# A change to a kernel

A Trainium2 kernel in raw Bass. Each change is traced through the code before it is run; then its result is given, and at the end why.

## The inputs

From the reference program:

~~~python
D_MODEL = 1024
BATCH = 1
SEQ = 256
DEPTH = 2
N_MIXERS = 2
N_A_LAYERS = (DEPTH + 1) // 2
N_B_LAYERS = DEPTH // 2
RMS_EPS = 1e-6
RWKV_HEAD = 64
RWKV_HEADS = D_MODEL // RWKV_HEAD
LORA_DECAY = 64
LORA_AAA = 64
LORA_GATE = 160
RWKV_GN_EPS = 64e-5
N_SHIFT = 6
RET_HEADS = 4
RET_QK = D_MODEL // RET_HEADS
RET_V = 2 * RET_QK
RET_CHUNK = 128
ROPE_BASE = 10000.0
D_FF = 2816
N_EXPERTS = 8
TOP_K = 2
D_FF_EXPERT = 3584
kernel_name = "hybrid_rwkv7_retnet_moe"
_drawn_inputs = setup_inputs
def setup_inputs(seed: int = 0) -> dict:
    key = jax.random.key(seed)
    ks = iter(jax.random.split(key, 48))
    D = D_MODEL
    NA, NB = N_A_LAYERS, N_B_LAYERS
    H, N = RWKV_HEADS, RWKV_HEAD
    def nrm(shape, scale):
        return jax.random.normal(next(ks), shape, jnp.float32) * scale
    def uni(shape, lo, hi):
        return jax.random.uniform(next(ks), shape, jnp.float32, lo, hi)
    inp = {}
    inp["x"] = nrm((BATCH, SEQ, D), 1.0)
    inp["norm_mix"] = 1.0 + nrm((DEPTH, D), 0.02)
    inp["norm_ffn"] = 1.0 + nrm((DEPTH, D), 0.02)
    inp["norm_final"] = 1.0 + nrm((D,), 0.02)
    inp["a_mu"] = uni((NA, N_SHIFT, D), 0.0, 1.0)
    inp["a_wr"] = nrm((NA, D, D), D ** -0.5)
    inp["a_wk"] = nrm((NA, D, D), D ** -0.5)
    inp["a_wv"] = nrm((NA, D, D), D ** -0.5)
    inp["a_wo"] = nrm((NA, D, D), D ** -0.5)
    inp["a_w0"] = uni((NA, D), -6.0, 1.0)
    inp["a_w1"] = nrm((NA, D, LORA_DECAY), D ** -0.5)
    inp["a_w2"] = nrm((NA, LORA_DECAY, D), 0.1 * LORA_DECAY ** -0.5)
    inp["a_a0"] = nrm((NA, D), 0.1)
    inp["a_a1"] = nrm((NA, D, LORA_AAA), D ** -0.5)
    inp["a_a2"] = nrm((NA, LORA_AAA, D), 0.1 * LORA_AAA ** -0.5)
    inp["a_g1"] = nrm((NA, D, LORA_GATE), D ** -0.5)
    inp["a_g2"] = nrm((NA, LORA_GATE, D), LORA_GATE ** -0.5)
    inp["a_kk"] = 0.85 + nrm((NA, D), 0.05)
    inp["a_ka"] = 1.0 + nrm((NA, D), 0.05)
    inp["a_rk"] = nrm((NA, H, N), 0.1)
    inp["a_gn_w"] = 1.0 + nrm((NA, D), 0.02)
    inp["a_gn_b"] = nrm((NA, D), 0.02)
    inp["b_wq"] = nrm((NB, D, RET_HEADS * RET_QK), D ** -0.5)
    inp["b_wk"] = nrm((NB, D, RET_HEADS * RET_QK), D ** -0.5)
    inp["b_wv"] = nrm((NB, D, RET_HEADS * RET_V), D ** -0.5)
    inp["b_wg"] = nrm((NB, D, RET_HEADS * RET_V), D ** -0.5)
    inp["b_wo"] = nrm((NB, RET_HEADS * RET_V, D), (RET_HEADS * RET_V) ** -0.5)
    inp["f_w1"] = nrm((NA, D, D_FF), D ** -0.5)
    inp["f_w3"] = nrm((NA, D, D_FF), D ** -0.5)
    inp["f_w2"] = nrm((NA, D_FF, D), D_FF ** -0.5)
    inp["m_router"] = nrm((NB, D, N_EXPERTS), D ** -0.5)
    inp["m_w1"] = nrm((NB, N_EXPERTS, D, D_FF_EXPERT), D ** -0.5)
    inp["m_w3"] = nrm((NB, N_EXPERTS, D, D_FF_EXPERT), D ** -0.5)
    inp["m_w2"] = nrm((NB, N_EXPERTS, D_FF_EXPERT, D), D_FF_EXPERT ** -0.5)
    return inp
def setup_inputs(seed=0):
    import zlib
    import numpy as np
    out = dict(_drawn_inputs(seed))
    spreads = {}
    factors = {'norm_final': 2.992, 'a_w1': 4.64, 'a_w2': 4.962}
    for name, (base, spread) in spreads.items():
        noise = np.random.default_rng([zlib.crc32(name.encode()), seed]).standard_normal(out[name].shape)
        drawn = base * np.exp(spread * noise) if base else spread * noise
        out[name] = __import__('jax').numpy.asarray(drawn.astype(out[name].dtype))
    for name, factor in factors.items():
        out[name] = (out[name] * factor).astype(out[name].dtype)
    return out
~~~

## The kernel

This version passes the check below. Parts that the changes do not touch are left out, as marked.

~~~python
import math
from contextlib import ExitStack
import numpy as np
import concourse.bass as bass
from concourse import mybir
F32 = mybir.dt.float32
F32R = mybir.dt.float32r
I32 = mybir.dt.int32
ALU = mybir.AluOpType
ACT = mybir.ActivationFunctionType
AX = mybir.AxisListType
P = 128
D = 1024
T = 256
KT = D // P
TT = T // P
EPS = 1e-6
GN_EPS = 64e-5
NH, HN = 16, 64
NP = NH // 2
CH = 64
NC = T // CH
LEVELS = 6
# ... lines 24 to 27 left out
FE = 3584
FJ = FE // 512
# ... lines 30 to 37 stand in the diff
U_W2 = FT
U_Q = U_W2 + FT // 2
# ... lines 40 to 50 left out
C_ID, C_ONE, C_TRI, C_IOTA, C_TIE, C_EIDX = 0, 128, 256, 384, 512, 576
C_COLS = 592
(V_NM0, V_NF0, V_NM1, V_NF1, V_MU, V_W0, V_A0, V_KK, V_KA, V_RK) = (0, 1, 2, 3, 4, 10, 11, 12, 13, 14)
P_ROUTER = 15 * KT
P_COLS = P_ROUTER + KT * NE
Q_BO, Q_MASK, Q_SEL, Q_MU, Q_EYE, Q_LOW0, Q_UP0, Q_LEV = 0, 128, 256, 258, 322, 386, 450, 514
Q_COLS = Q_LEV + (LEVELS - 1) * 64
# ... lines 58 to 75 left out
    for lv in range(LEVELS):
# ... lines 77 to 92 left out
        for m0, c0, n, at in ((0, 0, 256, 0), (128, 128, 128, 256)):
# ... lines 94 to 97 left out
def build(nc, x, consts, qconsts, tabs, params, rows, rstream, pstream, mstream, out):
    ctx = ExitStack()
    with ctx:
        def sb(name, cols, dt=F32):
            return ctx.enter_context(nc.sbuf_tensor(name, [P, cols], dt))
        def sem(name):
            return ctx.enter_context(nc.semaphore(name))
        PAIR_COLS, WORK = PAIRS * 2 * UNIT, 25088
        with nc.sbuf_tensor("mem", [P, RING * UNIT + PAIR_COLS + WORK], F32) as mem:
# ... lines 107 to 109 left out
        with nc.sbuf_tensor("work", [P, WORK], F32) as work:
# ... lines 111 to 116 left out
        route = sb("route", 384)
# ... lines 118 to 120 left out
        ps = ctx.enter_context(nc.psum_tensor("ps", [P, 8, 512], F32))
        def slot(p):
            return mem[:, p * SLOT:(p + 1) * SLOT]
        def r_unit(i):
            return mem[:, i % R_RING * R_UNIT:(i % R_RING + 1) * R_UNIT]
# ... lines 126 to 128 left out
        def pair(i):
            n = i % (M_PAIRS if i >= PRE else PAIRS)
            base, at = (pairs_r, n * 2 * UNIT) if n < PAIRS else (workr, 12288 + (n - PAIRS) * 2 * UNIT)
            return base[:, at:at + UNIT], base[:, at + UNIT:at + 2 * UNIT]
        def vec(v, k):
            return par[:, v * KT + k:v * KT + k + 1]
        hv = h[:, :].rearrange("p (t d) -> p t d", t=TT)
        ident = cst[:, C_ID:C_ID + P]
        ones = cst[:, C_ONE:C_ONE + P]
        def blk(n, count=1):
            return mem[:, 3 * SLOT + n * 2048:3 * SLOT + (n + count) * 2048]
        def fm(a):
            return a.rearrange("p (k t) -> p k t", k=KT)
        uP = mem[:, 3 * SLOT:3 * SLOT + KT * (T + 1)].rearrange("p (k t) -> p k t", k=KT)
        dxT = fm(blk(8))
# ... lines 144 to 150 stand in the diff
        BKh = blk(8, 2).rearrange("p (n c k) -> p n c k", n=NP, c=NC)
        UV = blk(12, 2).rearrange("p (c h v) -> p c h v", c=NC, h=NH)
        gtok = blk(14).rearrange("p (t d) -> p t d", t=TT)
        vtok_r = blk(15).rearrange("p (t d) -> p t d", t=TT)
# ... lines 155 to 159 left out
        sets = []
# ... lines 161 to 166 left out
        qc = mem[:, 2 * SLOT:2 * SLOT + Q_COLS]
        gnw = mem[:, 2 * SLOT + 1280:2 * SLOT + 2304]
        gnb = mem[:, 2 * SLOT + 2304:2 * SLOT + 3328]
        Xst = mem[:, 2 * SLOT + 3328:2 * SLOT + 3840].rearrange("p (n v) -> p n v", n=NP)
# ... lines 171 to 178 stand in the diff
        gsum = small[:, 128:144]
        gvar = small[:, 144:160]
        gsd = small[:, 160:176]
        ss = small[:, 0:16]
        sd = small[:, 16:32]
# ... lines 184 to 187 left out
        sq0 = blk(8).rearrange("p (t d) -> p t d", t=TT)
        xn_ = wk(0, 2048, "t d", t=TT)
# ... lines 190 to 195 stand in the diff
        hTh, hTl = (wk(a, FT * T, "f t", workr, f=FT) for a in (6144, 6144 + FT * T))
        sl = wk(2048, 512, "b t", b=2)
# ... lines 198 to 232 left out
        s_id = sem("consts_loaded")
        s_c = sem("tables_loaded")
        s_q = sem("rwkv_tables_loaded")
# ... lines 236 to 241 left out
        s_rr = sem("routing_root_ready")
        s_dg = sem("root_diagonals_ready")
# ... lines 244 to 249 stand in the diff
        s_dx = sem("token_difference_ready")
# ... lines 251 to 257 stand in the diff
        s_w = [sem(f"weights_{i}") for i in range(RING)]
        s_hi = sem("high_parts_ready")
# ... lines 260 to 271 left out
        s_pj = sem("projection_ready")
        s_pe = sem("projection_stored")
# ... lines 274 to 276 left out
        s_g = sem("cumulated_decay_ready")
        s_BK = sem("BK_ready")
        s_AR = sem("AR_ready")
        s_BKh = sem("BKhat_ready")
        s_z = sem("bonus_products_ready")
        s_uv = sem("V_in_place")
# ... lines 283 to 285 left out
        s_ja = sem("core_stored_by_scalar")
        s_seed = [sem(f"inverse_seeds_ready_{i}") for i in range(2)]
# ... lines 288 to 336 left out
        s_m1 = sem("moe_silu_ready")
        s_ma = sem("moe_act_ready")
# ... lines 339 to 349 stand in the diff
                 ("W", 1, 4), ("S", 1, 0), ("T", 1, 4), ("Y", 0, 0), ("R", 1, 4),
                 ("W", 1, 5), ("Q", 2, 0), ("Q", 2, 1), ("R", 1, 5),
                 ("X", 2, 0), ("Q", 3, 0), ("Q", 3, 1), ("U", 2, 0), ("S", 2, 0),
                 ("X", 3, 0), ("U", 3, 0), ("G", 0, 0), ("Y", 1, 0), ("G", 1, 0)]
# ... lines 354 to 362 stand in the diff
            mine = [j for j in jobs if who in stores[j[0]] and j[0] != "G"]
            count.update({(j, who): n + 1 for n, j in enumerate(mine)})
        def stored(job):
            if job[0] == "G":
                return [(s_ygT, 2 * job[1] + 2)]
            return [(s_ja if who == "a" else s_jd, count[job, who]) for who in stores[job[0]]]
        def made(job):
            return s_job, number[job] + 1
        def jbank(job, half=None):
            s = 2 * slot_of[job]
            if half is None:
                return ps[:, s:s + 2, :].rearrange("p b n -> p (b n)")
            return ps[:, s + half, :]
# ... lines 376 to 408 left out
        def _(sp):
            for t in range(TT):
# ... lines 411 to 444 stand in the diff
                             nil.unsqueeze(1).to_broadcast([P, 2 * (NI + 1), 512])).then_inc(done, 16)
            for c in range(2):
# ... lines 447 to 453 stand in the diff
                if i == 2:
# ... lines 455 to 491 left out
        def _(pool):
            chain = [0]
            def link(ins):
                chain[0] += 1
                ins.then_inc(p_step, 1)
# ... lines 497 to 518 stand in the diff
            v4 = vtok_r.rearrange("p t (h v) -> p (t h) v", h=NH)
            link(nc.gpsimd.tensor_tensor(v4, v4, bon.rearrange("p t h -> p (t h)").unsqueeze(2).to_broadcast(
                [P, TT * NH, HN]), ALU.mult))
            link(nc.gpsimd.tensor_tensor(vtok_r, vtok_r, gnb.unsqueeze(1).to_broadcast([P, TT, D]), ALU.add))
            nc.gpsimd.tensor_tensor(vtok_r, vtok_r, gtok, ALU.mult).then_inc(s_cb, 1)
            nc.gpsimd.tensor_tensor(gtok, gtok, gnw.unsqueeze(1).to_broadcast([P, TT, D]), ALU.mult).then_inc(s_cb, 1)
# ... lines 525 to 549 left out
        def _(a):
# ... lines 551 to 581 left out
            def take(j):
                a.wait_ge(s_pj, j + 1)
                return ps[:, j % 8, :]
            def store(j, dst, q, function=ACT.Copy):
                act_f(dst[:, q * 512:(q + 1) * 512], take(j), function).then_inc(s_pe, 1)
# ... lines 587 to 590 left out
            act_f(lor[64:128, :], b[64:128, 0:T], ACT.Copy).then_inc(s_pe, 1)
            a.wait_ge(s_kkr, 1)
            act_f(sqT, kkT, ACT.Square).then_inc(s_sq, 1)
            act_f(sg1, take(J_G1)[:, 0:T], ACT.Sigmoid).then_inc(s_pe, 1)
            b = take(J_G1 + 1)
            for r in range(4):
                ins = act_f(sg2[32 * r:32 * r + 32, :], b[0:32, 0:T], ACT.Sigmoid)
# ... lines 598 to 603 stand in the diff
                    for i in range(2):
# ... lines 605 to 629 stand in the diff
                        act_f(Xst[0:64].rearrange("p n v -> p (n v)"), jbank(j, 0)[0:64, :], ACT.Copy).then_inc(s_ja, 1)
                    elif kind == "U":
                        act_f(UV[up:up + 64, c, 0::2, :], jbank(j, 0)[up:up + 64, :].rearrange("p (n v) -> p n v", n=NP),
                              ACT.Copy).then_inc(s_ja, 1)
                    elif kind == "Y":
                        act_f(yS[:, c].rearrange("p (n x) v -> p x n v", x=2),
                              jbank(j).rearrange("p (x n v) -> p x n v", x=2, n=NP), ACT.Copy).then_inc(s_ja, 1)
                    elif kind == "G":
                        act_f(ygT[:, 0:4, c * P:(c + 1) * P], jbank(j, 0).rearrange("p (k s) -> p k s", k=4),
                              ACT.Copy).then_inc(s_ygT, 1)
                if number[j] == gn_root_after or j == ("Y", 1, 0):
                    a.wait_ge(s_gv, 1 if number[j] == gn_root_after else 2)
# ... lines 642 to 807 left out
        def _(v):
            chain = [0]
            V = nc.vector
            def link(ins):
                chain[0] += 1
                ins.then_inc(d_step, 1)
                v.wait_ge(d_step, chain[0])
# ... lines 815 to 826 left out
            def quarter_add(n, pos):
# ... lines 828 to 830 left out
                V.tensor_tensor(dst, dst, quarter_bank(n, c, t), ALU.add).then_inc(s_h, 1)
            def mean_square(n):
                v.wait_ge(s_ss, 2 + 4 * n)
                V.scalar_tensor_tensor(out=rstd[:, 2 * n:2 * n + 2], in0=ss4[:, n, 0, :], scalar=EPS, in1=ss4[:, n, 1, :],
                                       op0=ALU.add, op1=ALU.add).then_inc(s_ms, 1)
            def root(n):
                v.wait_ge(s_ms, n + 1)
                v.wait_ge(s_sd, n + 1)
# ... lines 839 to 849 stand in the diff
            v.wait_ge(s_ss, 2)
            V.tensor_scalar(rstd[:, 0:2], ss[:, 0:2], EPS, None, ALU.add).then_inc(s_ms, 1)
# ... lines 852 to 857 left out
            def normed(k):
# ... lines 859 to 865 stand in the diff
            def mixed(n, k):
                v.wait_ge(s_dx, k + 1)
                V.scalar_tensor_tensor(out=mix[n][:, k, :], in0=dxT[:, k, :], scalar=vec(V_MU + n, k),
                                       in1=uP[:, k, 1:T + 1], op0=ALU.mult, op1=ALU.add).then_inc(s_mx[n], 1)
# ... lines 870 to 875 left out
                    mixed(MK, k - 2)
# ... lines 877 to 883 stand in the diff
            for k in range(KT):
                ins = V.tensor_scalar(fm(kkT)[:, k, :], fm(kT)[:, k, :], vec(V_KK, k), None, ALU.mult)
            ins.then_inc(s_kkr, 1)
            v.wait_ge(s_pe, J_SS + 4)
# ... lines 888 to 890 left out
            v.wait_ge(s_pe, J_WA + 7)
            v.wait_ge(s_rs, 1)
            V.tensor_tensor_scan(gT, restart, dT, 0.0, ALU.mult, ALU.add).then_inc(s_g, 1)
            v.wait_ge(s_pe, J_WA + 8)
# ... lines 895 to 901 left out
            for o in range(2):
                for pos, src in ((o, kmT), (1 - o, aT)):
                    V.tensor_tensor(BK[:, :, o::2, pos, :], c4(src)[:, :, o::2, :], c4(giT)[:, :, o::2, :],
                                    ALU.mult).then_inc(s_BK, 1)
# ... lines 906 to 908 left out
            V.tensor_copy(gC.unsqueeze(2), gT.rearrange("p (c t) -> p c t", t=CH)[:, :, CH - 1:CH])
            v.wait_ge(s_pe, J_G + 4)
# ... lines 911 to 926 stand in the diff
                yf = y.rearrange("p h v -> p (h v)")
                tmp = UV[:, 0]
                bc = lambda z: z.unsqueeze(2).to_broadcast([P, NH, HN])
                if step == 0:
                    for done in stored(("Y", t, 0)):
                        v.wait_ge(*done)
# ... lines 933 to 952 left out
            for j in jobs:
                kind, c, n = j
                if "d" in stores[kind] and kind != "S":
                    v.wait_ge(*made(j))
                if kind == "Z":
                    V.tensor_copy(bon.rearrange("p t h -> p (t h)"), jbank(j)[:, 0:32]).then_inc(s_jd, 1)
# ... lines 959 to 962 left out
                elif kind in "MN":
# ... lines 964 to 966 left out
                    else:
                        V.tensor_tensor(s["Rf"], b3, wide(Q_UP0, 16), ALU.mult)
                        V.tensor_tensor(s["Mf"], b3, wide(Q_MU, 16), ALU.mult).then_inc(s_jd, 1)
# ... lines 970 to 975 stand in the diff
                elif kind == "X":
                    V.tensor_copy(Xst[64:128].rearrange("p n v -> p (n v)"), jbank(j, 1)[64:128, :]).then_inc(s_jd, 1)
                elif kind == "U":
                    up = 64 * (1 - c % 2)
                    V.tensor_copy(UV[up:up + 64, c, 1::2, :],
                                  jbank(j, 1)[up:up + 64, :].rearrange("p (n v) -> p n v", n=NP)).then_inc(s_jd, 1)
                elif kind == "S":
                    new, b3 = St[c], jbank(j, 0).rearrange("p (n v) -> p n v", n=NP)
                    if c == 0:
                        v.wait_ge(*made(j))
# ... lines 986 to 1300 left out
        def _(pe):
            owed = []
            def M(*args, **kw):
                ins = nc.tensor.matmul(*args, **kw)
                if owed:
                    ins.then_inc(owed.pop(), 1)
                return ins
# ... lines 1308 to 1326 left out
                if k % 2 == 0:
                    pe.wait_ge(s_uTd, 8 * (n - 1) + k + 2)
# ... lines 1329 to 1335 stand in the diff
                M(dst, left[0], right[1], start=False, stop=False, **kw)
                return M(dst, left[1], right[0], start=False, stop=stop, **kw)
# ... lines 1338 to 1342 left out
            def job(j):
                if j >= 8:
                    pe.wait_ge(s_pe, j - 7)
                return ps[:, j % 8, :]
            def arrived(i):
                pe.wait_ge(s_ra[i % R_RING], 16 * (i // R_RING + 1))
                return r_unit(i)
            banks = [job(J_K + q) for q in range(4)]
            for k in range(KT):
                w = arrived(k)
                pe.wait_ge(s_mx[MK], k + 1)
                for f in range(KT):
                    ins = M(banks[f // 2][:, (f % 2) * T:(f % 2 + 1) * T], w[:, f * P:(f + 1) * P], mix[MK][:, k, :],
                            start=(k == 0 and f % 2 == 0), stop=(k == KT - 1), skip_group_check=True)
                    if k == KT - 1 and f % 2:
                        ins.then_inc(s_pj, 1)
# ... lines 1359 to 1367 stand in the diff
                    pe.wait_ge(s_mx[n], k + 1)
                    ins = M(b[64 * m:64 * m + 64, 0:T], l1[:, k, 64 * m:64 * m + 64], mix[n][:, k, :],
                            start=(k == 0), stop=(k == KT - 1))
            ins.then_inc(s_pj, 1)
            for m in range(2):
                b = job(J_G1 + m)
                for k in range(KT):
                    pe.wait_ge(s_mx[MG], k + 1)
                    ins = M(b[0:32 if m else P, 0:T], l1[:, k, 128 + P * m:256 + 32 * m], mix[MG][:, k, :], start=(k == 0),
                            stop=(k == KT - 1))
                ins.then_inc(s_pj, 1)
            pe.wait_ge(s_sq, 1)
            pe.wait_ge(s_q, 48)
# ... lines 1381 to 1388 stand in the diff
                for i in range(2):
# ... lines 1390 to 1430 stand in the diff
                w = (wo2 if c else slot(0)).rearrange("p (k n) -> p k n", k=KT)
# ... lines 1432 to 1437 left out
            def wait_stored(job):
                for done in stored(job):
                    pe.wait_ge(*done)
            def slot_free(job):
                if before[job]:
                    wait_stored(before[job])
# ... lines 1444 to 1453 left out
            def state_part(job):
                slot_free(job)
                pair_of = [c for c in (2 * job[1], 2 * job[1] + 1) if c]
                wait_stored(("S", pair_of[-1] - 1, 0))
                for p_ in range(NP):
                    for c in pair_of:
                        for x_ in range(2):
# ... lines 1461 to 1468 stand in the diff
                    pe.wait_ge(s_ygT, 2)
                    wait_stored(("X", 3, 0))
                    mixer_output(0)
# ... lines 1472 to 1485 stand in the diff
                    for t in range(TT):
                        for p_ in range(NP):
                            ins = M(jbank(j)[:, 16 * t + 2 * p_:16 * t + 2 * p_ + 2], fm(rT)[:, p_, t * P:(t + 1) * P],
                                    qc[:, Q_SEL:Q_SEL + 2], start=True, stop=True)
                elif kind == "Q":
                    if (c, n) == (0, 0):
                        pe.wait_ge(s_AR, 3)
                    for q in range(4):
                        p_ = 4 * n + q
                        for x_ in range(2):
                            r = rows_of(x_)
# ... lines 1497 to 1502 stand in the diff
                elif kind in "WTR":
                    s = sets[c]
                    if n == 1:
                        pe.wait_ge(s_seed[c], 1)
                    elif kind == "W":
                        wait_stored(("T", c, n - 1))
                    else:
                        wait_stored(("R", c, n - 1))
                    if kind != "W":
                        wait_stored(("W", c, n))
                    left, right = {"W": "MT", "T": "RW", "R": "WR"}[kind]
                    ins = two_chunks(j, lambda i, r, p_: s[left][r, i, p_, :], lambda i, r, p_: s[right][r, i, p_, :])
# ... lines 1515 to 1521 stand in the diff
                                start=(p_ == 0), stop=(c == 0), skip_group_check=True)
                    if c:
                        wait_stored(("S", c - 1, 0))
# ... lines 1525 to 1528 left out
                elif kind == "U":
# ... lines 1530 to 1532 left out
                    wait_stored(("R", c // 2, LEVELS - 1))
# ... lines 1534 to 1546 left out
                elif kind == "Y":
# ... lines 1548 to 1550 left out
                    for hd in range(NH):
                        p_ = hd // 2
                        for i in range(2):
                            o = slice(64 * i, 64 * i + 64)
                            ins = M(jbank(j, hd % 2)[o, p_ * 64:(p_ + 1) * 64], Qm[2 * c + i][:, place(hd), 64:128],
                                    UV[:, 2 * c + i, hd, :], start=(p_ == 0 and c == 0 and i == 0), stop=True,
                                    skip_group_check=True)
# ... lines 1558 to 1572 left out
            for f in range(FT):
# ... lines 1574 to 1579 left out
                for i, k in order:
# ... lines 1581 to 1589 left out
                    ins = M(bank[:, 0:T], w[1][:, k, i, :], uT2[1][:, k, 0, :], start=False, stop=(k == KT - 1),
                            skip_group_check=True)
# ... lines 1592 to 1732 left out
            def router(t, c):
                for k in range(4 * c, 4 * c + 4):
                    ins = M(ps[:, 3, 8 * t:8 * t + 8], uT3[:, k, t * P:(t + 1) * P],
                            par[:, P_ROUTER + 8 * k:P_ROUTER + 8 * k + 8], start=(k == 0 and t == 0), stop=(k == KT - 1),
                            skip_group_check=True)
# ... lines 1738 to 1861 left out
def kernel(**inputs):
# ... lines 1863 to 1873 left out
    first = np.concatenate([g["a_w1"][0], g["a_a1"][0], g["a_g1"][0]], axis=1)
# ... lines 1875 to 1879 left out
    rstream = np.concatenate([lora] + [cols(g[n][0]) for n in ("a_wk", "a_wr", "a_wv", "a_wo")])
# ... lines 1881 to 1910 left out
~~~

## The check

Each version is built for the chip and then run in the instruction-level simulator with its race detector on. The run must end, and the outputs must be finite and agree with the reference within bounds. A version can fail by a data race, a semaphore race, a deadlock, NaN or inf, wrong values, a read of memory that it has not written, or a refusal by the build. The simulator fills memory that was never written with NaN and refuses most reads of bytes that still belong to an earlier tile.

## Change 1, to the kernel above

~~~diff
--- before.py
+++ after.py
@@ -30,8 +30,7 @@
 SLOT = 4096
 R_UNIT = 1024
 R_RING = 8
-R_UNITS = 3 * KT + 6
-L_COLS = KT * 288 + D
+R_UNITS = 3 * KT
 UNIT = 2048
 RING = 6
 PAIRS, M_PAIRS = 3, 6
@@ -144,7 +143,7 @@
         MR, MW, MK, MV, MA, MG = range(6)
         mix = [fm(blk(n)) for n in (3, 13, 12, 2, 10, 11)]
         kT, rT, aT = blk(4), blk(5), blk(6)
-        dT, restart, gT, giT = blk(7), blk(5), blk(11), blk(7)
+        dT, restart, gT, giT = blk(7), blk(13), blk(11), blk(7)
         sqT, kkT, kmT = blk(8), blk(9), blk(10)
         BK = blk(0, 2).rearrange("p (n c x t) -> p n c x t", n=NP, c=NC, x=2)
         BKT = blk(2, 2).rearrange("p (n c k) -> p n c k", n=NP, c=NC)
@@ -171,8 +170,10 @@
         assert Q_COLS <= 1280
         yS = mem[:, SLOT:SLOT + 2048].rearrange("p (t h v) -> p t h v", t=TT, h=NH)
         St = [mem[:, SLOT + 2048 + 512 * i:SLOT + 2560 + 512 * i].rearrange("p (n v) -> p n v", n=NP) for i in range(4)]
-        lora_sb = blk(16)
+        lora_sb = blk(16, 2)
         lor, sg1, sg2 = (lora_sb[:, n * T:(n + 1) * T] for n in range(3))
+        lora1 = blk(14, 2)[:, 0:KT * 288]
+        lora2, gate2a, gate2b = (lora_sb[:, 768 + n * D:768 + (n + 1) * D] for n in range(3))
         wo2 = blk(6, 2)
         gC = small[:, 64:96]
         bon = small[:, 96:128].rearrange("p (t h) -> p t h", t=TT)
@@ -190,6 +191,8 @@
         uT2 = [None] + [wk(a, 4096, "k x t", workr, k=KT, x=2) for a in (17408, 2048)]
         rrow = wk(22528, 256)
         diag = wk(22784, 256, "t s", t=TT)
+        rrow0 = route[:, 0:256]
+        diag0 = lora_sb[:, 3840:4096].rearrange("p (t s) -> p t s", t=TT)
         ss4 = small[:, 192:208].rearrange("p (n c t) -> p n c t", n=4, c=2)
         junks = [None] + [wk(a, 2048, "c t d", c=2, t=TT) for a in (11264, 0, 16384)]
         grow = wk(12288, 1024)
@@ -244,6 +247,9 @@
         s_rb = sem("root_row_ready")
         s_fr = sem("ffn_hidden_scaled")
         s_ra = [sem(f"rwkv_weights_{i}") for i in range(R_RING)]
+        s_l1 = sem("lora_first_loaded")
+        s_l2 = sem("lora_second_loaded")
+        s_l3 = sem("gate_second_loaded")
         s_wo = [sem(f"rwkv_output_weights_{c}") for c in range(2)]
         s_wf = sem("rwkv_output_weights_used")
         s_u = sem("normed_tile_ready")
@@ -251,7 +257,7 @@
         s_pad = sem("normed_pad_zeroed")
         s_mx = [sem(f"mix_{n}_tile_ready") for n in "rwkvag"]
         s_kt = sem("key_tile_projected")
-        s_vt = sem("value_tile_projected")
+        s_rt = sem("receptance_tile_projected")
         s_rs = sem("scan_restarts_ready")
         s_gi = sem("inverse_cumulated_decay_ready")
         s_ge = sem("cumulated_decay_exponentiated")
@@ -339,11 +345,14 @@
         s_ye = sem("expert_output_stored")
         s_fin = sem("final_ready")
         s_out = sem("output_written")
-        J_K, J_T1, J_G1, J_SS, J_WA, J_G, J_V, J_R, J_END = 0, 4, 5, 7, 11, 19, 23, 27, 31
-        jobs = [("M", 0, 0), ("N", 0, 0), ("B", 0, 0), ("B", 1, 0), ("B", 2, 0), ("B", 3, 0), ("Z", 0, 0)]
-        fill = {1: ("M", 1, 0), 2: ("N", 1, 0), 3: ("Q", 0, 0), 4: ("Q", 0, 1), 5: ("Q", 1, 0)}
+        J_K, J_T1, J_G1, J_SS, J_RA, J_WA, J_RB, J_G, J_END = 0, 4, 5, 7, 11, 13, 21, 23, 27
+        jobs = [("V", 0, 0), ("V", 1, 0), ("M", 0, 0), ("N", 0, 0), ("V", 2, 0), ("V", 3, 0)]
+        fill = {1: [("V", 4, 0)], 2: [("M", 1, 0), ("V", 5, 0)], 3: [("N", 1, 0), ("V", 6, 0)],
+                4: [("V", 7, 0), ("Z", 0, 0), ("Q", 0, 0)],
+                5: [("B", 0, 0), ("B", 1, 0), ("B", 2, 0), ("B", 3, 0), ("Q", 0, 1)]}
         for lv in range(1, LEVELS):
-            jobs += [("W", 0, lv), fill[lv]] + [("T", 0, lv)] * (lv < LEVELS - 1) + [("R", 0, lv)]
+            jobs += [("W", 0, lv)] + fill[lv] + [("T", 0, lv)] * (lv < LEVELS - 1) + [("R", 0, lv)]
+        jobs += [("Q", 1, 0)]
         jobs += [("W", 1, 1), ("Q", 1, 1), ("T", 1, 1), ("X", 0, 0), ("R", 1, 1),
                  ("W", 1, 2), ("U", 0, 0), ("T", 1, 2), ("S", 0, 0), ("R", 1, 2),
                  ("W", 1, 3), ("X", 1, 0), ("T", 1, 3), ("U", 1, 0), ("R", 1, 3),
@@ -354,9 +363,9 @@
         number = {j: n for n, j in enumerate(jobs)}
         last_slots = {("U", 2, 0): 0, ("S", 2, 0): 1, ("X", 3, 0): 2, ("U", 3, 0): 3, ("G", 0, 0): 1, ("Y", 1, 0): 0,
                       ("G", 1, 0): 1}
-        slot_of = {j: last_slots[j] if j in last_slots else n % 4 for n, j in enumerate(jobs)}
+        slot_of = {j: last_slots[j] if j in last_slots else (n + 2) % 4 for n, j in enumerate(jobs)}
         before = {j: next((i for i in reversed(jobs[:n]) if slot_of[i] == slot_of[j]), None) for n, j in enumerate(jobs)}
-        stores = {"B": "a", "T": "a", "R": "a", "Y": "a", "M": "d", "N": "d", "Z": "d", "Q": "d", "W": "d", "S": "d",
+        stores = {"V": "a", "B": "a", "T": "a", "R": "a", "Y": "a", "M": "d", "N": "d", "Z": "d", "Q": "d", "W": "d", "S": "d",
                   "X": "ad", "U": "ad", "G": "ad"}
         count = {}
         for who in "ad":
@@ -411,34 +420,23 @@
                 sp.dma_start(hv[:, t, :], x[:, t, :]).then_inc(s_x[t], 16)
             for i in range(R_UNITS):
                 n = i - R_RING
+                if i == KT:
+                    sp.dma_start(lora1, rstream[0, :, 0:KT * 288]).then_inc(s_l1, 16)
+                    sp.dma_start(lora2, rstream[0, :, KT * 288:KT * 288 + D]).then_inc(s_l2, 16)
+                    sp.dma_start(gate2a, rstream[1, :, 0:D]).then_inc(s_l3, 16)
+                    sp.dma_start(gate2b, rstream[1, 0:32, D:2 * D].unsqueeze(0).to_broadcast([4, 32, D])).then_inc(s_l3, 16)
                 if 0 <= n < KT - 1:
                     sp.wait_ge(s_kt, n + 1)
                 elif n == KT - 1:
                     sp.wait_ge(s_pj, J_K + 4)
-                elif KT <= n < KT + 2:
-                    sp.wait_ge(s_pj, J_G1 + 2)
-                elif KT + 2 <= n < KT + 4:
-                    sp.wait_ge(s_pj, J_WA + 8)
-                elif KT + 4 <= n < KT + 6:
-                    sp.wait_ge(s_pj, J_G + 4)
-                elif KT + 6 <= n < 2 * KT + 5:
-                    sp.wait_ge(s_vt, n - KT - 5)
-                elif n == 2 * KT + 5:
-                    sp.wait_ge(s_pj, J_V + 4)
-                if KT <= i < KT + 4:
-                    at = (i - KT) * R_UNIT
-                    n = min(R_UNIT, L_COLS - at)
-                    sp.dma_start(r_unit(i)[:, 0:n], rstream[0, :, at:at + n]).then_inc(s_ra[i % R_RING], 16)
-                elif i == KT + 4:
-                    sp.dma_start(r_unit(i), rstream[1, :, 0:D]).then_inc(s_ra[i % R_RING], 16)
-                elif i == KT + 5:
-                    sp.dma_start(r_unit(i), rstream[1, 0:32, D:2 * D].unsqueeze(0).to_broadcast([4, 32, D])
-                                 ).then_inc(s_ra[i % R_RING], 16)
-                else:
-                    k, w = (i, 2) if i < KT else (i - KT - 6, 6) if i < 2 * KT + 6 else (i - 2 * KT - 6, 4)
-                    sp.dma_start(r_unit(i).rearrange("p (c n) -> p c n", c=2),
-                                 rstream[w:w + 2, :, k * 512:(k + 1) * 512].rearrange("c p n -> p c n")
-                                 ).then_inc(s_ra[i % R_RING], 16)
+                elif KT <= n < 2 * KT - 1:
+                    sp.wait_ge(s_rt, n - KT + 1)
+                elif n == 2 * KT - 1:
+                    sp.wait_ge(s_pj, J_RB + 2)
+                k, w = i % KT, (2, 4, 6)[i // KT]
+                sp.dma_start(r_unit(i).rearrange("p (c n) -> p c n", c=2),
+                             rstream[w:w + 2, :, k * 512:(k + 1) * 512].rearrange("c p n -> p c n")
+                             ).then_inc(s_ra[i % R_RING], 16)
             sp.wait_ge(s_nil, 1)
             for rows_, done in ((sent, s_zero), (back, s_yw)):
                 sp.dma_start(rows_.rearrange("(p i) (b d) -> p (i b) d", p=P, b=2),
@@ -447,7 +445,7 @@
                 if c:
                     sp.wait_ge(*made(("U", 1, 0)))
                 else:
-                    sp.wait_ge(s_pj, J_R + 4)
+                    sp.wait_ge(*made(("V", 7, 0)))
                 sp.dma_start(wo2 if c else slot(0), rstream[8 + c]).then_inc(s_wo[c], 16)
             sp.wait_ge(s_ygT, 4)
             for i in (0, 1, 4, 5, 2, 3):
@@ -497,22 +495,33 @@
                 pool.wait_ge(p_step, chain[0])
             nc.gpsimd.memset(nil, 0.0).then_inc(s_nil, 1)
             nc.gpsimd.memset(uP[:, :, 0:1], 0.0).then_inc(s_pad, 1)
+            pool.wait_ge(s_pj, J_T1 + 1)
             link(nc.gpsimd.memset(restart, 1.0))
             nc.gpsimd.memset(restart.rearrange("p (c t) -> p c t", t=CH)[:, :, 0:1], 0.0).then_inc(s_rs, 1)
-            pool.wait_ge(s_pj, J_T1 + 1)
+            pool.wait_ge(s_g, 1)
             nc.gpsimd.memset(blk(12, 2), 0.0).then_inc(s_pz, 1)
-            pool.wait_ge(s_pe, J_V + 4)
+            pool.wait_ge(s_BK, 4)
+            pool.wait_ge(s_AR, 2)
+            nc.gpsimd.tensor_tensor(BKh[:, :, 0:NC - 1, :], BK.rearrange("p n c x t -> p n c (x t)")[:, :, 0:NC - 1, :],
+                                    gC.rearrange("p (n c) -> p n c", c=NC)[:, :, 0:NC - 1].unsqueeze(3).to_broadcast(
+                                        [P, NP, NC - 1, P]), ALU.mult).then_inc(s_BKh, 1)
             pool.wait_ge(s_pz, 1)
             for c in range(NC):
+                if c % 2 == 0:
+                    for m in range(4):
+                        for done in stored(("V", 2 * c + m, 0)):
+                            pool.wait_ge(*done)
+                if c == 2:
+                    for done in stored(("N", 1, 0)):
+                        pool.wait_ge(*done)
+                    pool.wait_ge(s_q, 48)
+                    seeds, eye = sets[1]["seeds"], qc[:, Q_EYE:Q_EYE + 64]
+                    nc.gpsimd.tensor_tensor(seeds, seeds, eye.unsqueeze(1).to_broadcast([P, 48, 64]),
+                                            ALU.add).then_inc(s_seed[1], 1)
                 r0 = 64 * (c % 2)
                 nc.gpsimd.tensor_copy(UV[r0:r0 + 64, c], vtok_r[r0:r0 + 64, c // 2, :].rearrange(
                     "p (h v) -> p h v", h=NH)).then_inc(s_uv, 1)
                 pool.wait_ge(s_uv, c + 1)
-            for done in stored(("N", 1, 0)):
-                pool.wait_ge(*done)
-            pool.wait_ge(s_q, 48)
-            seeds, eye = sets[1]["seeds"], qc[:, Q_EYE:Q_EYE + 64]
-            nc.gpsimd.tensor_tensor(seeds, seeds, eye.unsqueeze(1).to_broadcast([P, 48, 64]), ALU.add).then_inc(s_seed[1], 1)
             for done in stored(("Z", 0, 0)):
                 pool.wait_ge(*done)
             pool.wait_ge(s_uv, NC)
@@ -598,6 +607,8 @@
             ins.then_inc(s_pe, 1)
             for q in range(4):
                 store(J_SS + q, sqT, q, ACT.Sqrt)
+            for q in range(2):
+                store(J_RA + q, rT, q)
             for q in range(4):
                 for j, dst, v in ((J_WA + 2 * q, dT, V_W0), (J_WA + 2 * q + 1, aT, V_A0)):
                     b = take(j)
@@ -605,25 +616,25 @@
                         k = 2 * q + i
                         ins = act_f(fm(dst)[:, k, :], b[:, i * T:(i + 1) * T], ACT.Sigmoid, bias=vec(v, k))
                     ins.then_inc(s_pe, 1)
-            for q in range(4):
-                b = take(J_G + q)
-                act_f(gtok[:, q % 2, (q // 2) * 512:(q // 2 + 1) * 512], b, ACT.Copy).then_inc(s_pe, 1)
             a.wait_ge(s_g, 1)
             act_f(giT, gT, ACT.Exp, scale=math.exp(-0.5)).then_inc(s_gi, 1)
             a.wait_ge(s_gi, 1)
             act_f(gT, gT, ACT.Exp, scale=-math.exp(-0.5)).then_inc(s_ge, 1)
+            for q in range(2):
+                store(J_RB + q, rT, 2 + q)
             for q in range(4):
-                b = take(J_V + q)
-                act_f(vtok_r[:, q % 2, (q // 2) * 512:(q // 2 + 1) * 512], b, ACT.Copy).then_inc(s_pe, 1)
-            for q in range(4):
-                store(J_R + q, rT, q)
+                b = take(J_G + q)
+                act_f(gtok[:, q % 2, (q // 2) * 512:(q // 2 + 1) * 512], b, ACT.Copy).then_inc(s_pe, 1)
             for j in jobs:
                 kind, c, n = j
                 up = 64 * (1 - c % 2)
                 if "a" in stores[kind]:
                     a.wait_ge(*made(j))
-                    if kind == "B":
-                        act_f(BKT[:, 2 * c:2 * c + 2].rearrange("p n c k -> p (n c k)"), jbank(j), ACT.Copy).then_inc(s_ja, 1)
+                    if kind == "V":
+                        act_f(vtok_r[:, c // 4, c % 4 * T:(c % 4 + 1) * T], jbank(j, 0)[:, 0:T], ACT.Copy).then_inc(s_ja, 1)
+                    elif kind == "B":
+                        act_f(BKT[:, 2 * c:2 * c + 2, 0:NC - 1, :].rearrange("p n c k -> p n (c k)"),
+                              jbank(j).rearrange("p (n s) -> p n s", n=2)[:, :, 0:(NC - 1) * P], ACT.Copy).then_inc(s_ja, 1)
                     elif kind in "TR":
                         act_f(sets[c][kind].rearrange("p c n s -> p (c n s)"), jbank(j), ACT.Copy).then_inc(s_ja, 1)
                     elif kind == "X":
@@ -839,11 +850,11 @@
                 rsqrt(rstd[:, 2 * n:2 * n + 2], sd[:, 2 * n:2 * n + 2], small[:, 184:186])
             def root_diagonals(n):
                 for t in range(TT):
-                    ins = V.tensor_scalar(diag[:, t, :], ident, sd[:, 2 * n + t:2 * n + t + 1], None, ALU.mult)
+                    ins = V.tensor_scalar((diag if n else diag0)[:, t, :], ident, sd[:, 2 * n + t:2 * n + t + 1], None, ALU.mult)
                 ins.then_inc(s_dg, 1)
             def root_row(n):
                 v.wait_ge(s_rb, n + 1)
-                link(V.tensor_copy(rrow, ps[:, 7 if n else 0, 0:T]))
+                link(V.tensor_copy(rrow if n else rrow0, ps[:, 7 if n else 0, 0:T]))
             def split(i):
                 v.wait_ge(s_hi, i + 1)
                 V.tensor_tensor(pair(i)[1], unit(i), pair(i)[0].bitcast(F32), ALU.subtract).then_inc(s_lo, 1)
@@ -859,7 +870,7 @@
                 if k % 2 == 0:
                     v.wait_ge(s_nt, k // 2 + 1)
                 V.scalar_tensor_tensor(out=uP[:, k, 1:T + 1], in0=ps[:, 4 + k // 2, (k % 2) * T:(k % 2 + 1) * T],
-                                       scalar=vec(V_NM0, k), in1=rrow, op0=ALU.mult, op1=ALU.mult).then_inc(s_u, 1)
+                                       scalar=vec(V_NM0, k), in1=rrow0, op0=ALU.mult, op1=ALU.mult).then_inc(s_u, 1)
             def difference(k):
                 v.wait_ge(s_u, k + 1)
                 V.tensor_tensor(dxT[:, k, :], uP[:, k, 0:T], uP[:, k, 1:T + 1], ALU.subtract).then_inc(s_dx, 1)
@@ -877,7 +888,7 @@
             for k in range(KT):
                 mixed(MW, k)
                 mixed(MA, k)
-            for n in (MG, MV, MR):
+            for n in (MG, MR, MV):
                 for k in range(KT):
                     mixed(n, k)
             v.wait_ge(s_pe, J_K + 4)
@@ -911,16 +922,14 @@
             V.scalar_tensor_tensor(out=A3[:, :, 0, 1:CH], in0=c3(kkT)[:, :, 1:CH], scalar=-1.0,
                                    in1=c3(gT)[:, :, 0:CH - 1], op0=ALU.mult, op1=ALU.mult).then_inc(s_AR, 1)
             V.tensor_scalar(A3[:, :, 0, 0:1], c3(kkT)[:, :, 0:1], -1.0, None, ALU.mult).then_inc(s_AR, 1)
-            v.wait_ge(s_pe, J_END)
+            v.wait_ge(s_pe, J_RB + 2)
             V.tensor_tensor(A3[:, :, 1, :], c3(rT), c3(gT), ALU.mult).then_inc(s_AR, 1)
-            v.wait_ge(s_AR, 3)
-            for k in range(KT):
-                ins = V.scalar_tensor_tensor(out=fm(rT)[:, k, :], in0=fm(rT)[:, k, :], scalar=vec(V_RK, k),
-                                             in1=fm(kmT)[:, k, :], op0=ALU.mult, op1=ALU.mult)
-            ins.then_inc(s_z, 1)
-            v.wait_ge(s_BK, 4)
-            V.tensor_tensor(BKh.rearrange("p n c k -> p (n c) k"), BK.rearrange("p n c x t -> p (n c) (x t)"),
-                            gC.unsqueeze(2).to_broadcast([P, 32, P]), ALU.mult).then_inc(s_BKh, 1)
+            def bonus():
+                v.wait_ge(s_AR, 3)
+                for k in range(KT):
+                    ins = V.scalar_tensor_tensor(out=fm(rT)[:, k, :], in0=fm(rT)[:, k, :], scalar=vec(V_RK, k),
+                                                 in1=fm(kmT)[:, k, :], op0=ALU.mult, op1=ALU.mult)
+                ins.then_inc(s_z, 1)
             v.wait_ge(s_q, 48)
             def group_norm(t, step):
                 y = yS[:, t]
@@ -970,6 +979,7 @@
                         if c == 0:
                             v.wait_ge(s_jd, count[j, "d"])
                             V.tensor_tensor(s["seeds"], s["seeds"], wide(Q_EYE, 48), ALU.add).then_inc(s_seed[0], 1)
+                            bonus()
                 elif kind == "W":
                     V.tensor_tensor(sets[c]["Wf"], jbank(j).rearrange("p (x s) -> p x s", s=64),
                                     wide(Q_LEV + 64 * (n - 1), 16), ALU.mult).then_inc(s_jd, 1)
@@ -1329,7 +1339,7 @@
             def root_row(n):
                 pe.wait_ge(s_dg, n + 1)
                 for t in range(TT):
-                    ins = M(ps[:, 7 if n else 0, t * P:(t + 1) * P], ones, diag[:, t, :], start=True, stop=True)
+                    ins = M(ps[:, 7 if n else 0, t * P:(t + 1) * P], ones, (diag if n else diag0)[:, t, :], start=True, stop=True)
                 ins.then_inc(s_rb, 1)
             def M3(dst, left, right, start, stop, **kw):
                 M(dst, left[0], right[0], start=start, stop=False, **kw)
@@ -1359,9 +1369,8 @@
                 if k < KT - 1:
                     ins.then_inc(s_kt, 1)
             pe.wait_ge(s_u, KT)
-            for i in range(3):
-                arrived(R_RING + i)
-            l1 = mem[:, 0:KT * 288].rearrange("p (k n) -> p k n", k=KT)
+            pe.wait_ge(s_l1, 16)
+            l1 = lora1.rearrange("p (k n) -> p k n", k=KT)
             b = job(J_T1)
             for k in range(KT):
                 for m, n in enumerate((MW, MA)):
@@ -1381,8 +1390,21 @@
             for n in range(4):
                 M(job(J_SS + n), qc[:, Q_BO:Q_BO + P], sqT[:, n * 512:(n + 1) * 512], start=True,
                   stop=True).then_inc(s_pj, 1)
-            arrived(R_RING + 3)
-            l2 = mem[:, KT * 288:L_COLS]
+            def receptance(half, first):
+                banks = [job(first + i) for i in range(2)]
+                for k in range(KT):
+                    w = arrived(R_RING + k)
+                    pe.wait_ge(s_mx[MR], k + 1)
+                    for i in range(4):
+                        f = 4 * half + i
+                        ins = M(banks[i // 2][:, (i % 2) * T:(i % 2 + 1) * T], w[:, f * P:(f + 1) * P], mix[MR][:, k, :],
+                                start=(k == 0 and i % 2 == 0), stop=(k == KT - 1), skip_group_check=True)
+                        if k == KT - 1 and i % 2:
+                            ins.then_inc(s_pj, 1)
+                    if half and k < KT - 1:
+                        ins.then_inc(s_rt, 1)
+            receptance(0, J_RA)
+            pe.wait_ge(s_l2, 16)
             pe.wait_ge(s_pe, J_T1 + 1)
             for q in range(4):
                 pair_of = [job(J_WA + 2 * q + m) for m in range(2)]
@@ -1390,41 +1412,20 @@
                     k = 2 * q + i
                     for m in range(2):
                         r = slice(64 * m, 64 * m + 64)
-                        ins = M(pair_of[m][:, i * T:(i + 1) * T], l2[r, k * P:(k + 1) * P], lor[r, :], start=True, stop=True)
+                        ins = M(pair_of[m][:, i * T:(i + 1) * T], lora2[r, k * P:(k + 1) * P], lor[r, :], start=True, stop=True)
                         if i:
                             ins.then_inc(s_pj, 1)
-            g2a, g2b = (arrived(R_RING + i) for i in (4, 5))
+            receptance(1, J_RB)
+            pe.wait_ge(s_l3, 32)
             pe.wait_ge(s_pe, J_G1 + 2)
             banks = [job(J_G + q) for q in range(4)]
             for q in range(4):
                 t, n = q % 2, q // 2
-                M(banks[q], sg1[:, t * P:(t + 1) * P], g2a[:, n * 512:(n + 1) * 512], start=True, stop=False)
+                M(banks[q], sg1[:, t * P:(t + 1) * P], gate2a[:, n * 512:(n + 1) * 512], start=True, stop=False)
             for q in range(4):
                 t, n, r = q % 2, q // 2, slice(32 * q, 32 * q + 32)
-                M(banks[q], sg2[r, t * P:(t + 1) * P], g2b[r, n * 512:(n + 1) * 512], start=False,
+                M(banks[q], sg2[r, t * P:(t + 1) * P], gate2b[r, n * 512:(n + 1) * 512], start=False,
                   stop=True).then_inc(s_pj, 1)
-            banks = [job(J_V + q) for q in range(4)]
-            for k in range(KT):
-                w = arrived(R_RING + 6 + k)
-                pe.wait_ge(s_mx[MV], k + 1)
-                for q in range(4):
-                    t, n = q % 2, q // 2
-                    ins = M(banks[q], mix[MV][:, k, t * P:(t + 1) * P], w[:, n * 512:(n + 1) * 512], start=(k == 0),
-                            stop=(k == KT - 1))
-                    if k == KT - 1:
-                        ins.then_inc(s_pj, 1)
-                if k < KT - 1:
-                    ins.then_inc(s_vt, 1)
-            pe.wait_ge(s_mx[MR], KT)
-            for q in range(4):
-                b = job(J_R + q)
-                for i in range(2):
-                    f = 2 * q + i
-                    for k in range(KT):
-                        w = arrived(R_RING + 6 + KT + k)
-                        ins = M(b[:, i * T:(i + 1) * T], w[:, f * P:(f + 1) * P], mix[MR][:, k, :], start=(k == 0),
-                                stop=(k == KT - 1))
-                ins.then_inc(s_pj, 1)
             def mixer_output(q, between=None):
                 c, t = q // 2, q % 2
                 pe.wait_ge(s_wo[c], 16)
@@ -1461,8 +1462,6 @@
                             r, o = rows_of(x_), slice(64 * (c % 2), 64 * (c % 2) + 64)
                             M(jbank(job, x_)[o, p_ * 64:(p_ + 1) * 64], AR[r, p_, c, 1, :], St[c - 1][r, p_, :],
                               start=(p_ == 0), stop=False, skip_group_check=True)
-            pe.wait_ge(s_BK, 4)
-            pe.wait_ge(s_AR, 2)
             for j in jobs:
                 kind, c, n = j
                 if j == ("G", 1, 0):
@@ -1472,14 +1471,21 @@
                     wait_stored(("U", 3, 0))
                     mixer_output(2)
                 if number[j] < 4:
-                    pe.wait_ge(s_pe, (J_V + 3, J_R + 1, J_R + 3, J_END)[number[j]])
+                    pe.wait_ge(s_pe, (J_WA + 8, J_RB + 2, J_G + 3, J_G + 4)[number[j]])
                 if kind != "Y":
                     slot_free(j)
-                if kind == "B":
+                if kind == "V":
+                    t, m = c // 4, c % 4
+                    for k in range(KT):
+                        w = arrived(2 * R_RING + k)
+                        pe.wait_ge(s_mx[MV], k + 1)
+                        ins = M(jbank(j, 0)[:, 0:T], mix[MV][:, k, t * P:(t + 1) * P], w[:, m * T:(m + 1) * T],
+                                start=(k == 0), stop=(k == KT - 1))
+                elif kind == "B":
                     if c == 0:
                         pe.wait_ge(s_BKh, 1)
                     for i in range(2):
-                        for x_ in range(NC):
+                        for x_ in range(NC - 1):
                             ins = nc.tensor.transpose(jbank(j, i)[:, x_ * P:(x_ + 1) * P], BKh[:, 2 * c + i, x_, :], ident)
                 elif kind == "Z":
                     pe.wait_ge(s_z, 1)
@@ -1497,6 +1503,9 @@
                             ins = M(jbank(j, x_)[:, q * P:(q + 1) * P], BK[r, p_, c].rearrange("p x t -> p (x t)"),
                                     AR[r, p_, c].rearrange("p x t -> p (x t)"), start=True, stop=True)
                 elif kind in "MN":
+                    if j == ("M", 0, 0):
+                        pe.wait_ge(s_BK, 4)
+                        pe.wait_ge(s_AR, 2)
                     A_ = lambda i, r, p_: AR[r, p_, 2 * c + i, 0, :]
                     B_ = lambda i, r, p_: BK[r, p_, 2 * c + i, 1 - i, :]
                     ins = two_chunks(j, A_, B_) if kind == "M" else two_chunks(j, B_, A_)
@@ -1515,7 +1524,7 @@
                 elif kind == "X":
                     wait_stored(("Q", c, 0))
                     wait_stored(("Q", c, 1))
-                    pe.wait_ge(s_uv, NC)
+                    pe.wait_ge(s_uv, c + 1)
                     for hd in range(NH):
                         r, p_ = rows_of(hd), hd // 2
                         ins = M(jbank(j, hd % 2)[r, p_ * 64:(p_ + 1) * 64], Qm[c][:, place(hd), 0:64], UV[:, c, hd, :],
~~~

### Trace

1. Hunks in order.
- Constants: `R_UNITS` goes from 30 to 24, and `L_COLS` goes.
- `restart` moves from blk(5) to blk(13).
- `lora_sb` becomes blk(16, 2), with `lora2`, `gate2a` and `gate2b` inside it; `lora1` lies in blk(14, 2).
- `rrow0` goes into `route`, `diag0` into `lora_sb`.
- New semaphores `s_l1`, `s_l2`, `s_l3`; `s_rt` replaces `s_vt`.
- Job numbers: receptance is split into `J_RA` and `J_RB`, and the value projection becomes eight "V" jobs. Slots become `(n + 2) % 4`, and "V" is stored by "a".
- SP: the small matrices get their own DMAs, and the ring carries wk, wr, wv.
- Pool: later `restart`, BKh moved here for three chunks, UV per token half, seeds moved.
- ACT: the new store order, with "B" storing three chunks.
- DVE: `rrow0`, `diag0`, MR before MV, and the bonus moved into a function.
- PE: `receptance`, "V", three transposes per B half, and `s_uv` waited as c + 1.

2. Addresses. blk(n) begins at 12288 + 2048n. `mem` has 12288 + 12288 + 25088 = 49664 columns, and blk(16, 2) ends at 49152, in bounds. Within `lora_sb`, 0:768 holds lor/sg1/sg2, 768:1792 `lora2`, 1792:2816 `gate2a`, 2816:3840 `gate2b`, 3840:4096 `diag0`. They are disjoint. The old `rrow` and `diag` (work 22528 = blk 17) would have met `lora2` and the gates; for n = 0 the writer, the PE reader and `normed` all switch to the new names.

3. SP ring. Units 8..14 wait `s_kt` 1..7 and unit 15 waits `J_K + 4`. Units 16..22 wait `s_rt, n - KT + 1` = 1..7, and unit 23 waits `J_RB + 2` = 23. `s_rt` rises only under `if half and k < KT - 1`, seven times, on the second and last reader of each receptance unit. `arrived(8 + k)` waits 32 and `arrived(16 + k)` waits 48, matching the third DMA per slot. `(2, 4, 6)[i // KT]` gives wk, wr, wv as `rstream` concatenates them. `s_l3` is waited at 32, the total of its two DMAs, so no partial count is trusted.

4. Do the unguarded loads of `lora1` and its neighbours hit live bytes? They write blk 14 and 15 and lora_sb 768:3840. Printed early users include `sq0` (blk 8), `rrow0` and `diag0`, none of them there. Later, `gtok` (blk 14) is written at J_G and `vtok_r` (blk 15) by V stores, both after PE passed T1 and G1, the only readers of `lora1`.

5. Job numbers and banks. T1 4, G1 5-6, SS 7-10, RA 11-12 (banks 3, 4), WA 13-20 (5, 6, 7, 0, 1, 2, 3, 4), RB 21-22 (5, 6), G 23-26 (7, 0, 1, 2). ACT stores SS, RA, WA, RB, G in that order, so `s_pe` counts correctly. In receptance, `start` on i % 2 == 0 at k = 0 clears the bank's bits; the second half, start False, then overwrites and accumulates from k = 1.

6. First four jobs. Slots are 2, 3, 0, 1.
- V0 in bank 4 waits 21, so j = 20 is stored. Bank 5 still holds j = 21; does V0 touch it? `jbank(j, 0)[:, 0:T]` is bank 4 only.
- V1 in bank 6 waits 23, which covers j = 22.
- M in banks 0-1 waits 26, which covers 24 and 25.
- N in banks 2-3 waits 27, which covers 26.

Later jobs go through `before`, computed from `slot_of`. Near the end X2 falls in slot 0, Q30 in 1, Q31 in 2 and R(1,5) in 3, each found by `before`.

7. Circular wait? ACT: WA stores, `s_g`, two exps, RB, G. The scan that gives `s_g` needs `s_pe` 20 (J_WA + 7), before those. A3 waits `J_G + 4` = 27, so `s_AR` 2 needs ACT's G stores, which need only PE work before the jobs. V0 and V1 need neither BK nor AR; M(0,0) waits `s_BK` 4 and `s_AR` 2. Pool's BKh waits the same. Pool then waits V0-3, V4-7, N(1,0); PE reaches W(1,1), the user of `s_seed[1]`, well after V7. B waits `s_BKh`, needing no job. The waits close in one direction.

8. `restart` in blk 13 is the MW mix. Pool waits `J_T1 + 1`, after the last MW read on PE. The UV zeroing of blk 12-13 waits `s_g`, the scan that reads `restart`. Closed by `pool.wait_ge(s_g, 1)`.

9. BKh on Pool. It writes blk 8-9, sqT and kkT. `s_AR` 2 follows both A3 reads of kkT. The copy into `gC` carries no increment of its own, but precedes those A3 instructions on a strict-FIFO engine, which the Trainium skill's PSUM page states for VectorE; `s_AR` 2 covers it. Shapes are [P, 8, 3, 128] on all three operands, all in SBUF, so GpSimd may run it. Chunk 3 is left out; "S" jobs exist for c = 0..2 only, so BKT chunk 3 has no listed consumer.

10. BKT is blk 2-3 and MV is blk 2. The B jobs are in fill 5, V7 in fill 4, and ACT stores B after `made`, so every MV read has completed: the TensorE page states that matmuls complete in program order. `St` and `yS` overlay ring slots 4-7; S(0,0) and Y(0) are later than V7 as well. The wo load into slot 0 waits `made(("V", 7, 0))`.

11. Reordering against unseen buffers. The addresses of AR, Qm and `sets` are left out. M(1,0) and N(1,0) now precede B and Z, so set 1 would be damaging in blk 8-9 or blk 5. What is printed points elsewhere: wo2 at blk 6-7 is loaded only after U(1,0), the last use of set 0's R. `bonus()` runs on DVE before M(1,0) is stored, so kmT in blk 10 is dead by then, as is gT in blk 11 after `s_AR` 3. Q(0,0) follows Z, and Q(1,0) follows B. No printed line shows an overlap.

12. UV and V. The c = 0 and c = 1 copies read `vtok_r[:, 0]`, written by V0-3; c = 2 waits V(4..7). Does X's weaker `s_uv, c + 1` suffice? X(c) reads UV chunk c only, whose copy is increment c + 1, each waited in turn. U writes the other 64 rows. gtok's old cover, `J_V + 4`, is replaced by the V stores on `s_ja`, later on ACT's FIFO than the G stores.

13. `rT` is stored in halves: RA writes columns 0:1024 and RB 1024:2048, `fm` blocks f = 0..3 and 4..7. `A3[:, :, 1, :]` follows waits for 27 and 23, so both halves are in. Z waits `s_z`, from `bonus()` after N(0,0), ahead of Z in DVE's walk.

14. Weighing. No printed count, bank or range fails. The riskiest new access is V0 writing bank 4 while ACT may read bank 5 of the same slot, closed by `jbank(j, 0)[:, 0:T]` with `s_pe` 21. Next is Pool's read of `gC`, closed by `pool.wait_ge(s_AR, 2)`. The remaining doubt is the unseen placement of `sets` and Qm. The forecast is a pass.

Verdict before the run: it passes the check (chance of passing: 82 in 100).

### Result

The version passed the check. It also gave the right result on a Trainium2 chip.

## Why change 1 passed

A near version failed with a data race:

~~~text
RaceCondition: Single-core race (core 0)
WRITE(work) without proper synchronization with prior op WRITE(mem) that updates gate_second_loaded to 16, but this WRITE only waited on gate_second_loaded >= 0. The prior op is SDMA packets on HWDGE queue of SP (qSPDynamicHW) engines 0,1,2,3,4,5,6,7,8,9,10,11,12,13,14,15 (#12 on engine 0).
Prior Instruction I-64 :  SP DMACopy out=[dt.float32@mem_set+46848:[[49664, 128], [1, 1024]]] in=[dt.float32@rstream_set+524288:[[4096, 128], [1, 1024]]] queue=qSPDynamicHW mode=Copy oob_is_err=True cce_op=AluOpType.bypass single_packet=False ant_dge_precooked=True  update:S[gate_second_loaded]+=16
[cut]
~~~

From that version to this one:

~~~diff
--- before.py
+++ after.py
@@ -192,4 +192,6 @@
         rrow = wk(22528, 256)
         diag = wk(22784, 256, "t s", t=TT)
+        rrow0 = route[:, 0:256]
+        diag0 = lora_sb[:, 3840:4096].rearrange("p (t s) -> p t s", t=TT)
         ss4 = small[:, 192:208].rearrange("p (n c t) -> p n c t", n=4, c=2)
         junks = [None] + [wk(a, 2048, "c t d", c=2, t=TT) for a in (11264, 0, 16384)]
@@ -849,9 +851,9 @@
             def root_diagonals(n):
                 for t in range(TT):
-                    ins = V.tensor_scalar(diag[:, t, :], ident, sd[:, 2 * n + t:2 * n + t + 1], None, ALU.mult)
+                    ins = V.tensor_scalar((diag if n else diag0)[:, t, :], ident, sd[:, 2 * n + t:2 * n + t + 1], None, ALU.mult)
                 ins.then_inc(s_dg, 1)
             def root_row(n):
                 v.wait_ge(s_rb, n + 1)
-                link(V.tensor_copy(rrow, ps[:, 7 if n else 0, 0:T]))
+                link(V.tensor_copy(rrow if n else rrow0, ps[:, 7 if n else 0, 0:T]))
             def split(i):
                 v.wait_ge(s_hi, i + 1)
@@ -869,5 +871,5 @@
                     v.wait_ge(s_nt, k // 2 + 1)
                 V.scalar_tensor_tensor(out=uP[:, k, 1:T + 1], in0=ps[:, 4 + k // 2, (k % 2) * T:(k % 2 + 1) * T],
-                                       scalar=vec(V_NM0, k), in1=rrow, op0=ALU.mult, op1=ALU.mult).then_inc(s_u, 1)
+                                       scalar=vec(V_NM0, k), in1=rrow0, op0=ALU.mult, op1=ALU.mult).then_inc(s_u, 1)
             def difference(k):
                 v.wait_ge(s_u, k + 1)
@@ -1338,5 +1340,5 @@
                 pe.wait_ge(s_dg, n + 1)
                 for t in range(TT):
-                    ins = M(ps[:, 7 if n else 0, t * P:(t + 1) * P], ones, diag[:, t, :], start=True, stop=True)
+                    ins = M(ps[:, 7 if n else 0, t * P:(t + 1) * P], ones, (diag if n else diag0)[:, t, :], start=True, stop=True)
                 ins.then_inc(s_rb, 1)
             def M3(dst, left, right, start, stop, **kw):
~~~

The easiest place to break was the four DMAs SP now issues at `if i == KT:`, with no wait on DVE. The first fills `lora1` in blk(14, 2); the other three write straight into `lora_sb`, which spans blk(16, 2).

Recounted from the code: blk(16) starts at column 45056, so `gate2a` fills 46848 to 47872. The message's I-64 writes 1024 columns from `mem_set+46848`, and that is `gate2a`. With `work` after the ring and pairs, at 24576 (inferred, since the lines just before its declaration are left out), the old `rrow` is 47104 to 47360 and the old `diag` 47360 to 47616. Both lie inside `gate2a`.

The near version still used them for n = 0. A DVE write to `work` that had waited on `gate_second_loaded >= 0` was unordered with the DMA. The printed part of the message names the DMA but not the later write; since the version that passed moves only the n = 0 `diag` and `rrow`, it is a write to one of those. The rule comes from the message: a DMA's write and an engine's write to the same bytes need synchronization.

Here `diag0` is 48896 to 49152, past every target of these four DMAs, and `rrow0` lies in `route`. The DVE writer, the PE reader and `normed` all use the new names. In the kernel before the change, `rrow` and `diag` were safe because `lora_sb` was only blk(16) and the gate weights went through `r_unit`.

The trace in hindsight. The forecast was right. Step 2 decided it: it gives `diag0` its own columns and sees writer, reader and `normed` switch together. One false step: step 2's old `rrow` and `diag` "would have met `lora2` and the gates". `lora2` is 45824 to 46848 and `gate2b` 47872 to 48896; the old pair, 47104 to 47616, meets `gate2a` alone. Step 14 ranks bank 5 and `gC` as riskiest, not this overlap.

Step 11 rested on left-out lines for `sets`, Qm and AR, and inferred their place; the pass settles that no reported overlap arose in this run. Other users of `route` are also unprinted, and the simulator and chip runs showed no fault there.

To carry over. When a DMA is given a fixed buffer and issued early without a wait, convert every alias of those columns (here `work` names against `mem` blocks) to one numbering, and check that each other writer and reader lies outside it or is ordered with the DMA.
